# A change to a kernel

A Trainium2 kernel in raw Bass. Each change is traced through the code before it is run; then its result is given, and at the end why.

## The inputs

From the reference program:

~~~python
D_MODEL = 1024
BATCH = 1
SEQ = 512
DEPTH = 2
N_EVEN = (DEPTH + 1) // 2
N_ODD = DEPTH // 2
HG_HEADS = 4
HG_DK = 128
HG_DV = 128
HG_WIDTH = HG_HEADS * HG_DK
HG_CHUNK = 32
CV_CH = D_MODEL - HG_HEADS * HG_DV
CV_K = 31
IN_COLS = 4 * HG_WIDTH + 2 * CV_CH
POOL_WINDOWS = (2, 4, 8, 16)
POOL_GROUPS = len(POOL_WINDOWS)
POOL_CH = D_MODEL // POOL_GROUPS
MEM_LEN = 256
XA_HEADS = 4
XA_DH = D_MODEL // XA_HEADS
D_FF = -(-(8 * D_MODEL) // (3 * 256)) * 256
ALPHA = (2 * DEPTH) ** 0.25
BETA = (8 * DEPTH) ** -0.25
LN_EPS = 1e-5
RMS_EPS = 1e-6
N_A_LAYERS = DEPTH // 2
N_B_LAYERS = DEPTH - N_A_LAYERS
GLA_HEADS = 4
GLA_KEY_DIM = D_MODEL // 2
GLA_VAL_DIM = D_MODEL
GLA_HK = GLA_KEY_DIM // GLA_HEADS
GLA_HV = GLA_VAL_DIM // GLA_HEADS
GLA_GATE_RANK = 16
GLA_GATE_NORM = 16.0
GLA_CHUNK = 64
A_PROJ = 2 * GLA_KEY_DIM + 2 * GLA_VAL_DIM + GLA_GATE_RANK
SWA_HEAD_DIM = 64
SWA_Q_HEADS = D_MODEL // SWA_HEAD_DIM
SWA_GROUP = 8
SWA_KV_HEADS = SWA_Q_HEADS // SWA_GROUP
def setup_inputs(seed=0):
    out = dict(first_inputs(seed))
    for name, value in second_inputs(seed + 1).items():
        if name != "x":
            out[name + "_2"] = value
    return out
def setup_inputs(seed=0):
    import zlib
    import numpy as np
    out = dict(_drawn_inputs(seed))
    spreads = {}
    factors = {'lb_param': 4.502,
     'mem_ln_g': 8.0,
     'mem_ln_b': 3.469,
     'hg_norm_g': 8.0,
     'cv_b': 5.804,
     'cv_ln_g': 8.0,
     'cv_ln_b': 8.0,
     'pool_scale': 6.3,
     'a_onorm_2': 4.872,
     'kv_norm_2': 8.0,
     'b_sinks_2': 35.172,
     'ln_mlp_2': 3.784,
     'ln_final_2': 7.449}
    for name, (base, spread) in spreads.items():
        noise = np.random.default_rng([zlib.crc32(name.encode()), seed]).standard_normal(out[name].shape)
        drawn = base * np.exp(spread * noise) if base else spread * noise
        out[name] = __import__('jax').numpy.asarray(drawn.astype(out[name].dtype))
    for name, factor in factors.items():
        out[name] = (out[name] * factor).astype(out[name].dtype)
    return out
~~~

## The kernel

This version passes the check below. Parts that the changes do not touch are left out, as marked.

~~~python
import math
from contextlib import ExitStack
import numpy as np
import concourse.bass as bass
from concourse import mybir
F32 = mybir.dt.float32
F32R = mybir.dt.float32r
U32 = mybir.dt.uint32
ACT = mybir.ActivationFunctionType
ALU = mybir.AluOpType
AX = mybir.AxisListType
D, T, P = 1024, 512, 128
KT = D // P
TT = T // P
MEM = 256
MT = MEM // P
UNIT = 2048
FFN_CHUNKS = 2816 // 256
MLP_CHUNKS = 4096 // 256
TAPS = 31
HEADS = 4
ALPHA = 4.0 ** 0.25
# ... lines 23 to 28 stand in the diff
          ("ffn1", 3 * FFN_CHUNKS), ("glr", 1), ("gq", 2), ("gk", 2), ("gg", 4), ("gv", 4), ("go", 4),
          ("mlp0", 2 * MLP_CHUNKS), ("sk", 1), ("sv", 1), ("sq", 4), ("so", 4), ("mlp1", 2 * MLP_CHUNKS)]
UNITS = {}
N_UNITS = 0
for _name, _n in STAGES:
    UNITS[_name] = N_UNITS
# ... lines 35 to 42 left out
COL = {}
N_PARAMS = 0
for _name, _n in PARAMS:
# ... lines 46 to 52 stand in the diff
    CCOL[_name] = N_CONSTS
    N_CONSTS += _n
def rel_buckets():
    n = np.arange(128)
    large = 16 + (np.log(np.maximum(n, 1) / 16) / np.log(128 / 16) * 16).astype(np.int32)
    return np.where(n < 16, n, np.minimum(large, 31)).astype(np.int32)
def constants():
    c = np.zeros((128, N_CONSTS), np.float32)
    def put(name, a):
        c[:a.shape[0], CCOL[name]:CCOL[name] + a.shape[1]] = a
    i, j = np.arange(128)[:, None], np.arange(128)[None, :]
    put("ident", (i == j).astype(np.float32))
    put("flip", (i + j == 127).astype(np.float32))
    put("mask32", ((i <= j) & (i // 32 == j // 32)).astype(np.float32))
    put("mask64", ((i <= j) & (i // 64 == j // 64)).astype(np.float32))
# ... lines 68 to 74 stand in the diff
        dist = 255 - e
        hot[bucket[dist] if 0 <= dist < 128 else 32, e] = 1.0
    put("onehot", hot)
    return c
FILL = {}
def plan_banks():
    used, full = [0] * 8, [0] * 8
    def fill(key, bank, unit=None):
        FILL[key] = (bank, used[bank], 0, unit, full[bank] + 1, 0)
        used[bank] += 1
        full[bank] += unit is None
# ... lines 86 to 89 left out
        for key, b, unit in fills:
# ... lines 91 to 150 left out
        def step(h):
            if h < HEADS:
                fill((name, "s", h, 0), 4)
                fill((name, "s", h, 1), 5)
            if h >= 2:
                for d in range(2):
                    fill((name, "o", h - 2, d), 2 * (h % 2) + d)
            if 1 <= h <= HEADS:
                fill((name, "pT", h - 1, 0), 6)
                fill((name, "pT", h - 1, 1), 7)
# ... lines 161 to 201 left out
    pairs("g", 2), pairs("a1", 1), pairs("q", 2), token_pair("v", 0, TT)
    linear_attention("hg", HG_FILLER)
    norm("cvn")
    for l in range(2):
# ... lines 206 to 213 stand in the diff
        else:
            token_pair(FILLER["mixn1"], 0, MT)
        queries_ahead(f"xq{l}", cross(f"xa{l}"), HEADS + 2)
# ... lines 217 to 253 left out
    chunks("mlp1", False)
    norm("fin", False)
LOOP_TRIPS = {True: (FFN_CHUNKS - 1) // 2, False: (MLP_CHUNKS - 2) // 2}
# ... lines 257 to 262 stand in the diff
SO_FIRST = 13
plan_banks()
def at(i, per, c):
    return c if i is None else i * per + c
class Tally:
    def __init__(self, eng, sem):
        self.eng, self.sem, self.n, self.i, self.per = eng, sem, 0, None, 0
    def step(self, ins):
        ins.then_inc(self.sem, 1)
        self.n += 1
        return self.n
    def wait(self, n=None):
        self.eng.wait_ge(self.sem, at(self.i, self.per, self.n if n is None else n))
# ... lines 276 to 281 left out
class Seen:
    def __init__(self, eng, sems):
        self.eng, self.sems, self.n = eng, sems, {}
    def next(self, name, k=1):
        self.n[name] = self.n.get(name, 0) + k
        self.eng.wait_ge(self.sems[name], self.n[name])
    def skip(self, name, k):
        self.n[name] = self.n.get(name, 0) + k
SIGNALS = [
    "first_hi", "first_lo",
    "x_hi",
    "tile_ready",
# ... lines 294 to 299 left out
    "xn_ready",
# ... lines 301 to 303 left out
    "eb_ready", "kq_ready",
    "inter_done",
    "osq_ready", "y_ready",
# ... lines 307 to 313 stand in the diff
    "scaled",
    "kpad_ready",
    "out_ready",
]
def build(nc, x, mem, params, consts, table, w_gk2, sinks, w, out):
    scratch = nc.dram_tensor("rel_scratch", [16, 384], F32, kind="Internal").ap()
    with ExitStack() as ctx:
        def sb(stack, name, shape, dt=F32):
            return stack.enter_context(nc.sbuf_tensor(name, shape, dt))
        def new_sem(name):
            return ctx.enter_context(nc.semaphore(name))
        sem = {n: new_sem(n) for n in SIGNALS}
        first_half_loaded = new_sem("first_half_loaded")
        raw_loaded = [new_sem(f"raw_loaded{s}") for s in range(2)]
# ... lines 328 to 334 stand in the diff
        w_hi_ready, w_lo_ready, unit_used = new_sem("w_hi_ready"), new_sem("w_lo_ready"), new_sem("unit_used")
        bank_full = [new_sem(f"bank_full{b}") for b in range(8)]
        bank_free = [new_sem(f"bank_free{b}") for b in range(8)]
        act_steps, dve_steps, out_stored = new_sem("act_steps"), new_sem("dve_steps"), new_sem("out_stored")
        ones_ready = new_sem("ones_ready")
        prm = sb(ctx, "prm", [P, N_PARAMS])
        ident = sb(ctx, "ident", [P, P])
        ones = sb(ctx, "ones", [P, P])
        skb = sb(ctx, "skb", [P, 16])
        tab = sb(ctx, "tab", [33, 16])
        rtok = sb(ctx, "rtok", [P, TT])
        lbs = sb(ctx, "lbs", [P, 3, 4])
        lbm = sb(ctx, "lbm", [P, 4])
        lb0 = sb(ctx, "lb0", [P, 4])
        lb1 = sb(ctx, "lb1", [P, 4])
        rmax = sb(ctx, "rmax", [P, 2, TT])
        rsum = sb(ctx, "rsum", [P, 2, TT])
        rsnk = sb(ctx, "rsnk", [P, 2, TT])
# ... lines 353 to 362 stand in the diff
        xs = sb(ctx, "xs", [P, KT, T])
        xh = sb(ctx, "xh", [P, KT, T], F32R)
        alias = ExitStack()
        kend_hg = sb(alias, "kend_hg", [P, KT, T])[:, KT // 2:, :]
        alias.close()
        xl = sb(ctx, "xl", [P, KT, T], F32R)
        sum_x = sb(ctx, "sum_x", [P, T])
        sum_q = sb(ctx, "sum_q", [P, T])
        sq = sb(ctx, "sq", [P, 2, T])
# ... lines 372 to 392 left out
        keys, values = [mk, mk1], [mv, mv1]
        cross_mem = ExitStack()
        qf = sb(cross_mem, "qf", [P, KT, T])
        pr = sb(cross_mem, "pr", [P, 2, TT, MEM])
# ... lines 397 to 399 left out
        sil = sb(ffn_mem, "sil", [P, 2, T])
        fh = sb(ffn_mem, "fh", [P, 2, T])
        fhh = sb(ffn_mem, "fhh", [P, 2, 2, T], F32R)
# ... lines 403 to 412 stand in the diff
        mh = sb(second, "mh", [P, 2, 2, T])
        kend_gla = sb(alias, "kend_gla", [P, TT, 2 * P])[:, :, :]
        alias.close()
# ... lines 416 to 446 left out
        def bank(key):
            return banks[FILL[key][0]]
        def wait_full(eng, key, i=None):
            b, _, _, unit, n, per = FILL[key]
            if unit is None:
                eng.wait_ge(bank_full[b], at(i, per, n))
            else:
                eng.wait_ge(unit_used, at(i, per, unit + 1))
        def wait_free(eng, key, i=None):
            b, n, per = FILL[key][:3]
            if n:
                eng.wait_ge(bank_free[b], at(i, per, n))
        def wait_drained(eng, key, i=None):
            b, n, per = FILL[key][:3]
            eng.wait_ge(bank_free[b], at(i, per, n + 1))
# ... lines 462 to 467 left out
        def pair_keys(stage, n=4):
# ... lines 469 to 475 left out
        def _(sp):
            def load(s, n):
                sp.dma_start(w_raw[:, s, :], w[n, :, :]).then_inc(raw_loaded[s], 16)
            sp.dma_start(xs[:, 0:2, :], x[:, 0:2, :]).then_inc(x_loaded[0], 16)
            half = UNIT // 2
            sp.dma_start(w_raw[:, 0, 0:half], w[0, :, 0:half]).then_inc(first_half_loaded, 16)
            sp.dma_start(xs[:, 2:4, :], x[:, 2:4, :]).then_inc(x_loaded[1], 16)
            sp.dma_start(w_raw[:, 0, half:], w[0, :, half:]).then_inc(raw_loaded[0], 16)
            for c in range(2, 4):
                sp.dma_start(xs[:, 2 * c:2 * c + 2, :], x[:, 2 * c:2 * c + 2, :]).then_inc(x_loaded[c], 16)
            load(1, 1)
            with sp.Fori(1, N_UNITS // 2) as i:
                for s in range(2):
                    sp.wait_ge(w_lo_ready, i * 2 + (s - 1))
                    sp.dma_start(w_raw[:, s, :], w[bass.ds(i * 2 + s, 1), :, :].rearrange("a p n -> p (a n)"))\
                      .then_inc(raw_loaded[s], 16)
            for k in range(KT):
                sp.wait_ge(sem["out_ready"], k + 1)
                sp.dma_start(out[:, k, :], xs[:, k, :]).then_inc(out_stored, 16)
            sp.wait_ge(out_stored, 16 * KT)
        @block.gpsimd
        def _(pool):
            def const(dst, name, signal, rows=P):
                c = CCOL[name]
                pool.dma_start(dst, consts[0:rows, c:c + dict(CONSTS)[name]]).then_inc(signal, 16)
            pool.memset(ones[:, :], 1.0).then_inc(ones_ready, 1)
            pool.wait_ge(ones_ready, 1)
            pool.memset(cu[:, :, 0:TAPS - 1], 0.0).then_inc(ones_ready, 1)
            pool.dma_start(prm[:, :], params).then_inc(prm_loaded, 16)
            pool.wait_ge(x_loaded[3], 16)
            pool.dma_start(mk[:, :, :], mem).then_inc(mem_loaded, 16)
# ... lines 507 to 517 stand in the diff
            pool.wait_ge(ones_ready, 4)
            pool.dma_start(wgk[112:128, :], w_gk2).then_inc(wgk_loaded, 16)
            const(gmask[:, :], "mask64", gmask_loaded)
            const(scan64[:, :], "scan64", scan64_loaded)
            pool.wait_ge(unit_used, UNITS["mlp0"])
            const(kk[0:33, 0, 0:384], "onehot", onehot_loaded, 33)
            const(flip[:, :], "flip", flip_loaded)
# ... lines 525 to 530 left out
        def _(pe):
            seen = Seen(pe, sem)
            def mm(dst, a, b, start, stop):
                return pe.matmul(dst, a, b, start=start, stop=stop)
            def mm3(dst, a, b, start, stop):
                mm(dst, a[0], b[0], start, False)
                mm(dst, a[0], b[1], False, False)
                return mm(dst, a[1], b[0], False, stop)
            def full(ins, key):
                b, _, _, unit, _, _ = FILL[key]
                ins.then_inc(bank_full[b] if unit is None else unit_used, 1)
            def weights(c, lo, n):
                return w_hi[:, c % 2, lo:lo + n], w_lo[:, c % 2, lo:lo + n]
            def tile_ready(k):
                seen.next("tile_ready")
            def xtile(k):
                return xh[:, k, :], xl[:, k, :]
            def feature_unit(stage, j, src=xtile, n=T, ready=None):
                c = UNITS[stage] + j
                if c:
                    pe.wait_ge(w_lo_ready, c + 1)
# ... lines 552 to 560 left out
            def token_half(stage, p, half, src, tiles):
                c = UNITS[stage] + 2 * p + half
                pe.wait_ge(w_lo_ready, c + 1)
# ... lines 564 to 573 left out
                if half == 0:
                    last.then_inc(unit_used, 1)
            def layer_norm_sums(name, x_at, wait_tile, tiles=KT, all_tiles=False):
# ... lines 577 to 599 left out
            def xs_at(k):
                return xs[:, k, :]
            def residual_norm(name, keys_, all_tiles=False):
                layer_norm_sums(name, xs_at, lambda k: wait_drained(pe, keys_[k]), all_tiles=all_tiles)
# ... lines 604 to 617 left out
            def linear_attention(name, chunk, q, k, states, kend, kpad, v_at, dv, filler):
# ... lines 619 to 621 left out
                def unit(j):
# ... lines 623 to 705 left out
            def out_tiles(l, tiles):
                stage = f"xo{l}"
                c = UNITS[stage]
                if tiles[0] == 0:
                    pe.wait_ge(w_lo_ready, c + 1)
# ... lines 711 to 758 left out
            def chunks(name, ready):
# ... lines 760 to 762 left out
                def up(tag, c, i=None, ready=None):
                    for which in ("g", "u") if gate else ("u",):
                        pe.wait_ge(w_lo_ready, at(i, per, c + 1))
# ... lines 766 to 777 left out
                def down(tag, c, chunk, i=None):
                    pe.wait_ge(w_lo_ready, at(i, per, c + 1))
# ... lines 780 to 802 left out
            def first_ready(k):
                if k == 0:
                    seen.next("first_lo")
                if k == KT // 2:
                    pe.wait_ge(w_lo_ready, 1)
# ... lines 808 to 831 left out
            def mixed(j, tiles, ready=None):
                c = UNITS["mixo"] + j
                if tiles[0] == 0:
                    pe.wait_ge(w_lo_ready, c + 1)
                    for m in range(2):
                        wait_free(pe, ("mixo", j, m))
                for k in tiles:
                    if ready:
                        ready(k)
                    for m in range(2):
                        last = mm3(bank(("mixo", j, m))[:, :], weights(c, k * 256 + m * P, P), xtile(k), k == 0, k == KT - 1)
                        if k == KT - 1:
                            full(last, ("mixo", j, m))
            mixed(0, range(0, 3), tile_ready)
            layer_norm_sums("cvn", lambda k: cacc[:, k, :], lambda k: pe.wait_ge(sem["conv_ready"], k + 1), 4, all_tiles=True)
            mixed(0, range(3, 4), tile_ready)
            mixed(1, range(0, 4))
            mixed(0, range(4, KT), tile_ready)
            mixed(1, range(4, KT))
# ... lines 851 to 856 stand in the diff
                queries_ahead(f"xq{l}", cross_attention(l), HEADS + 2, tile_ready)
                out_tiles(l, range(4, KT))
                for j in range(1, 4):
                    feature_unit(f"xo{l}", j)
                residual_norm(f"xan{l}", pair_keys(f"xo{l}"))
                if l == 0:
                    filler(FILLER["xan0"])
                chunks(f"ffn{l}", tile_ready)
# ... lines 865 to 882 stand in the diff
            def first_queries(k):
                if k == 0:
                    pe.wait_ge(w_lo_ready, c + 2)
                    for m in range(2):
                        wait_free(pe, ("gq", 0, m))
                for m in range(2):
                    last = mm3(bank(("gq", 0, m))[:, :], weights(c + 1, k * 256 + m * P, P), xtile(k), k == 0, k == KT - 1)
# ... lines 890 to 921 left out
            pe.wait_ge(table_loaded, 16)
# ... lines 923 to 947 left out
            pe.wait_ge(w_lo_ready, c + 1)
# ... lines 949 to 1010 left out
            def half_unit(stage, j, m, tiles, src, ready=None):
                c = UNITS[stage] + j
                if tiles[0] == 0:
                    pe.wait_ge(w_lo_ready, c + 1)
# ... lines 1015 to 1041 left out
        def _(act):
            seen = Seen(act, sem)
            steps = Tally(act, act_steps)
            def give(ins, name):
                ins.then_inc(sem[name], 1)
            def split_hi(c, i=None, per=0):
                if c >= N_UNITS:
                    return
                act.wait_ge(raw_loaded[c % 2], at(i, 8 * per, 16 * (c // 2 + 1)))
                if c >= 2:
                    act.wait_ge(unit_used, at(i, per, c - 1))
                act.activation(w_hi[:, c % 2, :], w_raw[:, c % 2, :], ACT.Copy).then_inc(w_hi_ready, 1)
            def drain(key, dst, src, func=ACT.Copy, i=None, **kw):
                wait_full(act, key, i)
                free(act.activation(dst, src, func, **kw), key)
            def drain_pair(stage, j, dst, n=T, func=ACT.Copy, **kw):
                for m in range(2):
                    drain((stage, j, m), dst(m), bank((stage, j, m))[:, 0:n], func, **kw)
            def high(k, src, scale=None, dst=None):
                kw = {} if scale is None else {"scale": scale}
                give(act.activation((xh if dst is None else dst)[:, k, :], src, ACT.Copy, **kw), "x_hi")
# ... lines 1063 to 1066 left out
            def inverse_root(dst, name):
                steps.step(act.activation(dst, dst, ACT.Ln))
                steps.wait()
                give(act.activation(dst, dst, ACT.Exp, scale=-0.5), name)
            def mean_stats(name, n, count=T, split=None):
                if split:
                    split_hi(split)
                key = (name, "mean")
                wait_full(act, key)
                give(act.activation(mean[:, 0:count], bank(key)[:, 0:count], ACT.Copy, scale=1.0 / n), "mean_ready")
                free(act.activation(rstd[:, 0:count], bank(key)[:, 0:count], ACT.Square, scale=1.0 / n), key)
                seen.next("var_ready")
                inverse_root(rstd[:, 0:count], "rstd_ready")
# ... lines 1080 to 1086 stand in the diff
                        drain_pair(stage, j, lambda m: mk1[:, f + m, :], MEM)
                    else:
                        f = 512 * "ab".index(stage[3])
                        for t in range(MT * j):
                            drain((stage, 0, t), mv1[:, t * D + f:t * D + f + T], bank((stage, 0, t))[:, :])
                for k in range(KT):
# ... lines 1093 to 1098 stand in the diff
                    seen.next("zn_ready")
                    give(act.activation(xs[:, k, :], xs[:, k, :], ACT.Identity, scale=col(f"{param}_g{l}", k),
                                        bias=col(f"{param}_b{l}", k)), "xn_ready")
                    then(k)
            def behind(name):
                if name == "ffnn1":
                    return UNITS["gq"]
                return UNITS[FILLER[name]] + 1 if name in FILLER else None
            xn_made = [0]
            def own_xn():
                xn_made[0] += 1
                act.wait_ge(sem["xn_ready"], xn_made[0])
            def high_of_xs(k):
                own_xn()
                high(k, xs[:, k, :])
            def residual(keys, c0, n_units, norm, n=D, first=0, gain=None):
                for j in range(n_units):
                    if j >= first:
                        split_hi(c0 + j + 1)
                    for m in range(2):
                        k = 2 * j + m
                        wait_drained(act, keys[k])
# ... lines 1121 to 1131 left out
            def chunks(name, final_squares=True):
# ... lines 1133 to 1137 left out
                def up(tag, c, chunk, i=None):
                    if not (gate and tag == "first"):
                        split_hi(c + 1, i, per)
                    if gate:
                        for m in range(2):
                            key = (name, tag, "g", m)
                            drain(key, sil[:, m, :], bank(key)[:, :], ACT.Silu, i)
# ... lines 1145 to 1171 left out
            def linear_attention(name, chunk, b_, eb, kend, kpad, scale, dv, out_tile, filler, last_values, before_last=None):
# ... lines 1173 to 1180 left out
                def unit(j):
                    if filler:
# ... lines 1183 to 1187 left out
                        else:
                            for t in range(MT * (jj % 2)):
                                f = t * D + jj // 2 * T
                                drain((stage, jj // 2, t), mv[:, f:f + T], bank((stage, jj // 2, t))[:, :])
# ... lines 1192 to 1201 left out
                for h in range(HEADS):
# ... lines 1203 to 1219 left out
                    for d in range(dv):
                        drain((name, "o", h, d), out_tile(h, d), bank((name, "o", h, d))[:, :])
# ... lines 1222 to 1242 left out
            def cross_attention(l):
                name = f"xa{l}"
                def step(h):
                    if h >= 2:
                        key = (name, "pT", h - 2, 0)
                        drain(key, pT[:, h % 2, 0, :], bank(key)[:, :])
                    if h < HEADS:
                        seen.next("rowmax_ready")
                        for t in range(TT):
                            key = (name, "s", h, t // 2)
                            last = act.activation(pr[:, h % 2, t, :], bank(key)[:, (t % 2) * MEM:(t % 2 + 1) * MEM], ACT.Exp,
                                                  bias=rmax[:, h % 2, t:t + 1], accum_out=rsum[:, h % 2, t:t + 1])
                            if t % 2:
                                free(last, key)
                    if h >= 2:
                        for d in range(2):
                            key = (name, "o", h - 2, d)
                            wait_full(act, key)
                            high(2 * (h - 2) + d, bank(key)[:, :])
# ... lines 1262 to 1265 left out
            for half in range(2):
                a = slice(half * UNIT // 2, (half + 1) * UNIT // 2)
                act.wait_ge(raw_loaded[0] if half else first_half_loaded, 16)
                act.activation(w_hi[:, 0, a], w_raw[:, 0, a], ACT.Copy).then_inc(w_hi_ready if half else sem["first_hi"], 1)
# ... lines 1270 to 1307 left out
            steps.wait()
# ... lines 1309 to 1313 left out
            def values_out():
                for t in range(TT):
                    drain(("v", 0, t), hv[:, t, :], bank(("v", 0, t))[:, :])
# ... lines 1317 to 1325 left out
            for k in range(4):
                seen.next("zn_ready")
                steps.step(act.activation(cacc[:, k, :], cacc[:, k, :], ACT.Silu, scale=col("cv_g", k), bias=col("cv_lb", k)))
                steps.wait()
                high(4 + k, cacc[:, k, :])
            residual(pair_keys("mixo"), UNITS["mixo"], 4, None, first=1)
            for l in range(2):
# ... lines 1333 to 1336 left out
                queries_ahead(lambda j: j and split_hi(UNITS[f"xq{l}"] + j + 1),
                              lambda j: drain_pair(f"xq{l}", j, lambda m: qf[:, 2 * j + m, :], scale=0.0625),
                              cross_attention(l), HEADS + 2)
                residual(pair_keys(f"xo{l}"), UNITS[f"xo{l}"], 4, f"xan{l}")
                stage = FILLER.get(f"xan{l}")
                apply_norm("xa", l, high_of_xs, UNITS[stage or f"ffn{l}"], stage)
                act.preload_act_table_set("silu_and_others")
                chunks(f"ffn{l}")
# ... lines 1345 to 1365 stand in the diff
                square(k, xs[:, k, :])
            apply_norm("ffn", 1, first_rms, None)
            split_hi(UNITS["gq"] + 1)
            rms_stats("r0")
            split_hi(UNITS["gq"] + 2)
            for h in range(HEADS):
# ... lines 1372 to 1377 left out
                steps.wait()
                steps.step(act.activation(t, t, ACT.Exp, scale=-1.0))
                steps.wait()
# ... lines 1381 to 1391 left out
            def gated_values_out(p):
                for t in range(TT):
                    key = ("gv", p, t)
                    drain(key, gv[:, t, p * T:(p + 1) * T], bank(key)[:, :], scale=rtok[:, t:t + 1])
# ... lines 1396 to 1408 left out
            def drain_bias(m):
                key = ("bias", m)
                drain(key, bias[:, 2 * m:2 * m + 2, :], bank(key)[:, :].rearrange("p (h k) -> p h k", h=2), scale=-1.0)
# ... lines 1412 to 1421 left out
            def swa(it):
                if it >= 2:
                    lo = P if it % 2 == 0 else 0
                    for j in range(2):
                        key = ("swa", "pT", it - 2, j)
                        drain(key, spT[:, it % 2, j, lo:T], bank(key)[:, lo:T])
# ... lines 1428 to 1449 left out
            drain(("svT", 0), vt[:, :], bank(("svT", 0))[:, :])
# ... lines 1451 to 1457 left out
        def _(dve):
# ... lines 1459 to 1461 left out
            def give(ins, name):
                ins.then_inc(sem[name], 1)
                made[name] = made.get(name, 0) + 1
            def own(name):
                dve.wait_ge(sem[name], made[name])
            def split_lo(c, i=None, per=0):
                if c >= N_UNITS:
                    return
                dve.wait_ge(w_hi_ready, at(i, per, c + 1))
                dve.tensor_tensor(w_lo[:, c % 2, :], w_raw[:, c % 2, :], w_hi[:, c % 2, :].bitcast(F32), ALU.subtract)\
                   .then_inc(w_lo_ready, 1)
            def rest(k, src, gain=None, hi=None, lo=None):
                h, l = (xh if hi is None else hi)[:, k, :].bitcast(F32), (xl if lo is None else lo)[:, k, :]
                seen.next("x_hi")
                if gain is None:
                    return dve.tensor_tensor(l, src, h, ALU.subtract)
                return dve.scalar_tensor_tensor(l, src, gain, h, ALU.mult, ALU.subtract)
# ... lines 1479 to 1492 left out
            def xs_at(k):
# ... lines 1494 to 1502 left out
            def sums_behind(k, keys, has_mean):
                last = KT - SUMMED - 1
                for j in (k - 1, k) if k == last else (k - 1,):
                    if 1 <= j and k <= last:
                        wait_drained(dve, keys[j])
                        add_to_sums(j, has_mean, xs_at)
            def add(k, key, alpha=None, i=None):
# ... lines 1510 to 1514 left out
            def variance(name, n, count=T):
# ... lines 1516 to 1519 left out
                free(dve.scalar_tensor_tensor(r, bank(key)[:, 0:count], 1.0 / n, r, ALU.mult, ALU.subtract), key)
                wait_drained(dve, key)
                give(dve.tensor_scalar(r, r, 0.0, LN_EPS, ALU.max, ALU.add), "var_ready")
# ... lines 1523 to 1529 stand in the diff
                seen.next("mean_ready")
                centre(0)
                variance(name, n)
                for k in range(1, 4):
                    centre(k)
                if stage:
# ... lines 1536 to 1547 stand in the diff
                        split_lo(unit + 1)
                then(tiles - 1)
                if unit is not None and split_behind is None:
                    split_lo(unit + 3 if stage else unit + 1)
            def rest_of_xs(k):
                seen.skip("xn_ready", 1)
                give(rest(k, xs[:, k, :]), "tile_ready")
            def scale_residual():
# ... lines 1556 to 1558 left out
                steps.wait()
            def late_rest(gain, l):
                for k in range(KT):
                    give(rest(k, xs[:, k, :], col(f"{gain}_g{l}", k)), "tile_ready")
            def chunks(name, has_mean):
# ... lines 1564 to 1610 left out
                keys = last_down_keys(name)
# ... lines 1612 to 1615 left out
            def conv_taps(pair):
                done = [0, 0]
                for j in range(TAPS):
                    for m in range(2):
# ... lines 1620 to 1624 left out
                        else:
                            dve.wait_ge(dve_steps, done[m])
                            ins = dve.scalar_tensor_tensor(a, u, wj, a, ALU.mult, ALU.add)
# ... lines 1628 to 1637 left out
            def linear_attention(name, chunk, q, k, b_, eb, kend, mask, states, dv, out_tile, gate_at, gain_at, filler, after_first=None, before_last=None):
# ... lines 1639 to 1642 left out
                def prepare(h):
# ... lines 1644 to 1648 left out
                    steps.wait()
# ... lines 1650 to 1652 left out
                def unit(j):
# ... lines 1654 to 1656 left out
                def state_steps(h, t):
# ... lines 1658 to 1661 left out
                    for c in range(n):
# ... lines 1663 to 1669 left out
                        else:
                            ins = dve.scalar_tensor_tensor(to, states[:, (i % slots) * w_:(i % slots + 1) * w_],
# ... lines 1672 to 1675 left out
                        else:
                            steps.step(ins)
                            steps.wait()
                def normed(h):
                    seen.next("rstd_ready")
                    for d in range(dv):
                        o = out_tile(h, d)
                        steps.step(dve.tensor_tensor(o, o, rstd[:, :], ALU.mult))
                        steps.wait()
# ... lines 1685 to 1687 left out
                        give(rest(dv * h + d, out_tile(h, d)), "tile_ready")
# ... lines 1689 to 1731 left out
            def cross_attention(l):
                name = f"xa{l}"
                def step(h, unit=None):
                    if 2 <= h < HEADS + 2:
                        key = (name, "pT", h - 2, 1)
                        wait_full(dve, key)
                        free(dve.tensor_copy(pT[:, h % 2, 1, :], bank(key)[:, :]), key)
                    if 1 <= h <= HEADS:
                        g = h - 1
                        wait_drained(dve, (name, "s", g, 1))
                        wait_drained(dve, (name, "s", g, 0))
                        steps.step(dve.reciprocal(rinv[:, g % 2, :], rsum[:, g % 2, :]))
                        steps.wait()
                        for t in range(TT):
                            p_ = pr[:, g % 2, t, :]
                            last = dve.tensor_scalar(p_, p_, rinv[:, g % 2, t:t + 1], None, ALU.mult)
                        give(last, "p_ready")
                    if unit is not None:
                        split_lo(unit)
                    if h < HEADS:
                        for g in range(2):
                            key = (name, "s", h, g)
                            wait_full(dve, key)
                            m = rmax[:, h % 2, 2 * g:2 * g + 2]
                            last = dve.reduce_max(m, bank(key)[:, :].rearrange("p (t n) -> p t n", t=2), AX.X)
                        steps.step(last)
                        steps.wait()
                        m = rmax[:, h % 2, :]
                        give(dve.tensor_scalar(m, m, -1.0, None, ALU.mult), "rowmax_ready")
                    if h >= 3:
                        for d in range(2):
                            key = (name, "o", h - 3, d)
                            wait_full(dve, key)
                            free(rest(2 * (h - 3) + d, bank(key)[:, :]), key)
                return step
            for k in range(2):
                give(rest(k, xs[:, k, :]), "tile_ready")
            for half, ready in ((slice(0, UNIT // 2), "first_lo"), (slice(UNIT // 2, UNIT), None)):
# ... lines 1770 to 1773 left out
                dve.tensor_tensor(w_lo[:, 0, half], w_raw[:, 0, half], w_hi[:, 0, half].bitcast(F32), ALU.subtract)\
                   .then_inc(sem[ready] if ready else w_lo_ready, 1)
                if ready:
                    for k in range(2, 4):
                        give(rest(k, xs[:, k, :]), "tile_ready")
            for k in range(4, KT):
                give(rest(k, xs[:, k, :]), "tile_ready")
# ... lines 1781 to 1783 left out
            steps.wait()
            steps.step(dve.tensor_tensor(lbm[:, :], lbm[:, :], lbp[:, 2, :], ALU.max))
            steps.wait()
# ... lines 1787 to 1789 left out
            steps.wait()
            steps.step(dve.tensor_tensor(lbm[:, :], lbm[:, :], lbs[:, 2, :], ALU.add))
            steps.wait()
            steps.step(dve.reciprocal(lbm[:, :], lbm[:, :]))
            steps.wait()
            steps.step(dve.tensor_tensor(lb0[:, :], lbs[:, 0, :], lbm[:, :], ALU.mult))
            steps.wait()
# ... lines 1797 to 1839 left out
            steps.wait()
# ... lines 1841 to 1867 left out
            for l in range(2):
                stage = FILLER[f"mixn{l}"]
                normalise(f"mixn{l}", D, xs_at, KT, rest_of_xs, UNITS[stage], stage)
                step = cross_attention(l)
                split_lo(UNITS[f"xq{l}"] + 2)
                for h in range(HEADS + 3):
                    step(h, UNITS[f"xq{l}"] + 3 + h if h < 2 else None)
                residual(pair_keys(f"xo{l}"), UNITS[f"xo{l}"], 4, True, ALPHA)
                stage = FILLER.get(f"xan{l}")
# ... lines 1877 to 1928 stand in the diff
                add_to_sums(k, False, xs_at)
            normalise("ffnn1", D, xs_at, KT, first_rms, UNITS["glr"], split_behind=2)
            split_lo(UNITS["gq"] + 1)
            mean_square(("r0", "sq"), D)
# ... lines 1933 to 2006 left out
            dve.wait_ge(sinks_loaded, 16)
            steps.step(dve.tensor_scalar(nskb[:, :], skb[:, :], -1.0, None, ALU.mult))
            steps.wait()
            for m in range(8):
                wait_drained(dve, ("bias", m))
            def swa(it):
                if 1 <= it <= SWA_ITEMS:
                    g = it - 1
                    for j in range(2):
# ... lines 2016 to 2018 left out
                        steps.wait()
                        steps.step(dve.reciprocal(d_, d_))
                        steps.wait()
# ... lines 2022 to 2106 left out
    return np.concatenate([out[name] for name, _ in STAGES])
# ... lines 2108 to 2116 left out
    return np.concatenate([v[name].reshape(n, P) for name, n in PARAMS]).T
# ... lines 2118 to 2141 left out
~~~

## The check

Each version is built for the chip and then run in the instruction-level simulator with its race detector on. The run must end, and the outputs must be finite and agree with the reference within bounds. A version can fail by a data race, a semaphore race, a deadlock, NaN or inf, wrong values, a read of memory that it has not written, or a refusal by the build. The simulator fills memory that was never written with NaN and refuses most reads of bytes that still belong to an earlier tile.

## Change 1, to the kernel above

~~~diff
--- before.py
+++ after.py
@@ -23,6 +23,7 @@
 LN_EPS, RMS_EPS = 1e-5, 1e-6
 NEG = -1e30
 POOL_W = (2, 4, 8, 16)
+BAND = P + max(POOL_W)
 STAGES = [("ag0", 1), ("a0", 1), ("ag1", 1), ("f", 2), ("g", 2), ("a1", 1), ("q", 2), ("v", 2),
           ("mk0", 4), ("mv0", 4), ("mixo", 4), ("mk1a", 2), ("xq0", 4), ("xo0", 4), ("mk1b", 2),
           ("ffn0", 3 * FFN_CHUNKS), ("mv1a", 2), ("pool", 1), ("mv1b", 2), ("xq1", 4), ("xo1", 4),
@@ -46,7 +47,7 @@
     COL[_name] = N_PARAMS
     N_PARAMS += _n
 CONSTS = [("ident", 128), ("flip", 128), ("mask32", 128), ("mask64", 128), ("scan32", 512), ("scan64", 512),
-          ("invpos", 16), ("onehot", 384)]
+          ("window", 2 * 4 * 144), ("onehot", 384)]
 CCOL = {}
 N_CONSTS = 0
 for _name, _n in CONSTS:
@@ -68,7 +69,11 @@
     t = np.arange(512)
     put("scan32", np.broadcast_to((t % 32 != 0).astype(np.float32), (128, 512)))
     put("scan64", np.broadcast_to((t % 64 != 0).astype(np.float32), (128, 512)))
-    put("invpos", np.broadcast_to((1.0 / np.arange(1, 17)).astype(np.float32), (128, 16)))
+    i, j = np.arange(128)[:, None], np.arange(BAND)[None, :]
+    inside = [(i <= j) & (j < i + width) for width in POOL_W]
+    put("window", np.concatenate(
+        [near / np.float32(width) - (i == j) for near, width in zip(inside, POOL_W)]
+        + [near / np.minimum(j + 1, width).astype(np.float32) - (i == j) for near, width in zip(inside, POOL_W)], axis=1))
     hot = np.zeros((33, 384), np.float32)
     bucket = rel_buckets()
     for e in range(384):
@@ -206,8 +211,17 @@
         if l == 0:
             pairs("mixo", 4)
         else:
-            for m in range(KT):
-                fill(("pool", 0, m), (4 + m) % 8, UNITS["pool"] if m == KT - 1 else None)
+            def pool_values(g):
+                for half in range(2):
+                    fill(("pool", "z", g, half), 2 * ((g + 1) % 2) + half, UNITS["pool"] if 2 * g + half == KT - 1 else None)
+            def pool_means(g):
+                for m in (2 * g, 2 * g + 1):
+                    fill(("pool", 0, m), (6 + m) % 4 + 4)
+            pool_values(0)
+            for g in range(4):
+                if g < 3:
+                    pool_values(g + 1)
+                pool_means(g)
         norm(f"mixn{l}")
         if l == 0:
             pairs(FILLER["mixn0"], 2)
@@ -257,6 +271,7 @@
 FILLER = {"mixn0": "mk1a", "xan0": "mk1b", "ffnn0": "mv1a", "mixn1": "mv1b"}
 SUMMED = 2
 QUERIES_BEHIND = 2
+POOL_TILES = 5 * KT
 HG_FILLER = [("mk0", j) for j in range(4)] + [("mv0", j) for j in range(4)]
 SWA_ITEMS = 16
 SWA_QUERIES = range(12)
@@ -307,7 +322,6 @@
     "conv_ready",
     "rowmax_ready", "p_ready",
     "hh_ready", "h_ready", "hf_ready",
-    "pool_ready",
     "z_ready", "lsig_ready",
     "e_ready",
     "gate_ready",
@@ -328,7 +342,7 @@
         x_loaded = [new_sem(f"x_loaded{s}") for s in range(4)]
         mem_loaded, prm_loaded, ident_loaded = new_sem("mem_loaded"), new_sem("prm_loaded"), new_sem("ident_loaded")
         scan32_loaded, hmask_loaded = new_sem("scan32_loaded"), new_sem("hmask_loaded")
-        invpos_loaded, sinks_loaded, table_loaded = new_sem("invpos_loaded"), new_sem("sinks_loaded"), new_sem("table_loaded")
+        window_loaded, sinks_loaded, table_loaded = new_sem("window_loaded"), new_sem("sinks_loaded"), new_sem("table_loaded")
         wgk_loaded, scan64_loaded, gmask_loaded = new_sem("wgk_loaded"), new_sem("scan64_loaded"), new_sem("gmask_loaded")
         onehot_loaded, vec_stored, hankel_loaded = new_sem("onehot_loaded"), new_sem("vec_stored"), new_sem("hankel_loaded")
         flip_loaded = new_sem("flip_loaded")
@@ -353,10 +367,8 @@
         rinv = sb(ctx, "rinv", [P, 2, TT])
         hdec = sb(ctx, "hdec", [P, 2, 16])
         hmask = gmask = flip = sb(ctx, "mask", [P, P])
-        PAD = 16
-        invpos = sb(ctx, "invpos", [P, PAD])
         nskb = sb(ctx, "nskb", [P, 16])
-        sb(ctx, "row_pad", [P, 104])
+        sb(ctx, "row_pad", [P, 120])
         w_raw = sb(ctx, "w_raw", [P, 2, UNIT])
         w_hi = sb(ctx, "w_hi", [P, 2, UNIT], F32R)
         w_lo = sb(ctx, "w_lo", [P, 2, UNIT], F32R)
@@ -403,10 +415,9 @@
         fhl = sb(ffn_mem, "fhl", [P, 2, 2, T], F32R)
         ffn_mem.close()
         pool_mem = ExitStack()
-        pp = sb(pool_mem, "pp", [P, KT, T])
-        pa = sb(pool_mem, "pa", [P, KT, PAD + T])
-        pb = sb(pool_mem, "pb", [P, 2, PAD + T])
-        ptmp = sb(pool_mem, "ptmp", [P, 2, PAD])
+        zt = sb(pool_mem, "zt", [P, 4, TT, 2 * P])
+        sb(pool_mem, "pool_pad", [P, KT, T])
+        window = sb(pool_mem, "window", [P, 2, 4, BAND])
         pool_mem.close()
         first.close()
         second = ExitStack()
@@ -507,11 +518,12 @@
             const(sum_q[:, :], "scan32", scan32_loaded)
             const(hmask[:, :], "mask32", hmask_loaded)
             const(ident[:, :], "ident", ident_loaded)
-            const(invpos[:, :], "invpos", invpos_loaded)
             pool.dma_start(skb[:, :], sinks.partition_broadcast(P)).then_inc(sinks_loaded, 16)
             pool.wait_ge(ones_ready, 2)
             pool.memset(tab[32:33, :], NEG).then_inc(ones_ready, 1)
             pool.dma_start(tab[0:32, :], table[0:32, :]).then_inc(table_loaded, 16)
+            pool.wait_ge(unit_used, UNITS["xq0"])
+            const(window[:, :, :, :].rearrange("p a g t -> p (a g t)"), "window", window_loaded)
             pool.wait_ge(unit_used, UNITS["glr"])
             pool.wait_ge(ones_ready, 3)
             pool.memset(wgk[96:128, :], 0.0).then_inc(ones_ready, 1)
@@ -851,6 +863,36 @@
             for j in range(2, 4):
                 feature_unit("mixo", j)
             residual_norm("mixn0", pair_keys("mixo"))
+            def pool_values(g):
+                c = UNITS["pool"]
+                if g == 0:
+                    pe.wait_ge(w_lo_ready, c + 1)
+                for half in range(2):
+                    wait_free(pe, ("pool", "z", g, half))
+                for k in range(2):
+                    tile_ready(2 * g + k)
+                    h, l_ = xtile(2 * g + k)
+                    for half in range(2):
+                        key = ("pool", "z", g, half)
+                        for s in range(2):
+                            a = slice((2 * half + s) * P, (2 * half + s + 1) * P)
+                            last = mm3(bank(key)[:, s * 256:(s + 1) * 256], (h[:, a], l_[:, a]),
+                                       weights(c, (2 * g + k) * 256, 256), k == 0 and s == 0, k == 1 and s == 1)
+                        if k == 1:
+                            full(last, key)
+            def pool_means(g):
+                for half in range(2):
+                    wait_drained(pe, ("pool", "z", g, half))
+                for m in range(2):
+                    key = ("pool", 0, 2 * g + m)
+                    wait_free(pe, key)
+                    for t in range(TT):
+                        last = mm(bank(key)[:, t * P:(t + 1) * P], zt[:, g, t, m * P:(m + 1) * P],
+                                  window[:, 1 if t == 0 else 0, g, 0:P], True, t == 0)
+                        if t:
+                            last = mm(bank(key)[:, t * P:t * P + BAND - P], zt[:, g, t - 1, m * P:(m + 1) * P],
+                                      window[:, 0, g, P:BAND], False, True)
+                    full(last, key)
             for l in range(2):
                 filler(FILLER[f"mixn{l}"])
                 wait_drained(pe, ("mv0", 1, 1) if l == 0 else ("mk1b", 1, 1))
@@ -865,18 +907,13 @@
                 residual_norm(f"ffnn{l}", last_down_keys(f"ffn{l}"))
                 if l == 0:
                     filler(FILLER["ffnn0"])
-                    c = UNITS["pool"]
-                    pe.wait_ge(w_lo_ready, c + 1)
-                    for m in range(KT):
-                        g = m // 2
-                        if m % 2 == 0:
-                            seen.next("tile_ready", 2)
-                        wait_free(pe, ("pool", 0, m))
-                        for k in range(2):
-                            last = mm3(bank(("pool", 0, m))[:, :], weights(c, (2 * g + k) * 256 + (m % 2) * P, P),
-                                       xtile(2 * g + k), k == 0, k == 1)
-                        full(last, ("pool", 0, m))
-                    residual_norm("mixn1", [("pool", 0, m) for m in range(KT)], all_tiles=True)
+                    pool_values(0)
+                    pe.wait_ge(window_loaded, 16)
+                    for g in range(4):
+                        if g < 3:
+                            pool_values(g + 1)
+                        pool_means(g)
+                    residual_norm("mixn1", [("pool", 0, m) for m in range(KT)])
             c = UNITS["glr"]
             pe.wait_ge(w_lo_ready, c + 1)
             wait_free(pe, ("glr", 0, 0))
@@ -1080,7 +1117,7 @@
             def rms_stats(name):
                 wait_drained(act, (name, "sq"))
                 inverse_root(rstd[:, :], "rstd_ready")
-            def apply_norm(param, l, then, n, stage=None):
+            def apply_norm(param, l, then, n, stage=None, between=None):
                 def copy_out(j):
                     if stage[:2] == "mk":
                         f = 4 * "ab".index(stage[3]) + 2 * j
@@ -1093,6 +1130,8 @@
                     if stage is None:
                         if k == 4 and n is not None:
                             split_hi(n + 1)
+                    elif between:
+                        between(k, copy_out)
                     elif k in (1, 4):
                         copy_out(k // 3)
                         split_hi(n + 2 + k // 3)
@@ -1345,21 +1384,45 @@
                 act.preload_act_table_set("natural_log_exp_and_others")
                 mean_stats(f"ffnn{l}", D, split=behind(f"ffnn{l}"))
                 if l == 0:
-                    def pool_input(k):
-                        own_xn()
-                        give(act.activation(pa[:, k, PAD:], xs[:, k, :], ACT.Copy), "x_hi")
-                        if k >= 2 and k % 2 == 0:
-                            pooled(k // 2 - 1)
-                    def pooled(g):
-                        for k in (2 * g, 2 * g + 1):
-                            seen.next("pool_ready")
-                            high(k, pp[:, k, :])
-                            give(act.activation(xs[:, k, :], xs[:, k, :], ACT.Copy, scale=ALPHA), "scaled")
-                    apply_norm("ffn", 0, pool_input, UNITS[FILLER["ffnn0"]], FILLER["ffnn0"])
-                    pooled(3)
-                    for k in range(KT):
+                    n = UNITS[FILLER["ffnn0"]] + 2
+                    seen.skip("tile_ready", POOL_TILES)
+                    def values_out(g):
+                        for half in range(2):
+                            key = ("pool", "z", g, half)
+                            drain(key, zt[:, g, 2 * half:2 * half + 2, :],
+                                  bank(key)[:, :].rearrange("p (t n) -> p t n", t=2))
+                    def scaled(k):
+                        seen.next("tile_ready")
+                        give(act.activation(xs[:, k, :], xs[:, k, :], ACT.Copy, scale=ALPHA), "scaled")
+                    def pool_square(k):
                         wait_drained(act, ("pool", 0, k))
                         square(k, xs[:, k, :])
+                    def between(k, copy_out):
+                        if k == 2:
+                            split_hi(n)
+                        if k == 4:
+                            copy_out(1)
+                            values_out(0)
+                        if k == 6:
+                            values_out(1)
+                    apply_norm("ffn", 0, high_of_xs, n - 2, FILLER["ffnn0"], between)
+                    split_hi(n + 1)
+                    scaled(0)
+                    scaled(1)
+                    values_out(2)
+                    scaled(2)
+                    scaled(3)
+                    pool_square(0)
+                    pool_square(1)
+                    values_out(3)
+                    scaled(4)
+                    scaled(5)
+                    pool_square(2)
+                    pool_square(3)
+                    scaled(6)
+                    scaled(7)
+                    for k in range(4, KT):
+                        pool_square(k)
             def first_rms(k):
                 own_xn()
                 high(k, xs[:, k, :], col("mix2_g0", k))
@@ -1523,7 +1586,7 @@
             def mean_square(key, n):
                 wait_full(dve, key)
                 free(dve.tensor_scalar(rstd[:, :], bank(key)[:, :], 1.0 / n, RMS_EPS, ALU.mult, ALU.add), key)
-            def normalise(name, n, x_at, tiles, then, unit=None, stage=None, split_behind=None):
+            def normalise(name, n, x_at, tiles, then, unit=None, stage=None, split_behind=None, split_ahead=None):
                 centred = {}
                 def centre(k):
                     centred[k] = steps.step(dve.tensor_tensor(x_at(k), x_at(k), mean[:, :], ALU.subtract))
@@ -1536,12 +1599,14 @@
                     split_lo(unit + 1)
                 seen.next("rstd_ready")
                 for k in range(tiles):
-                    if stage and k == 2:
+                    if stage and k == 2 and split_ahead is None:
                         split_lo(unit + 2)
                     steps.wait(centred[k])
                     give(dve.tensor_tensor(x_at(k), x_at(k), rstd[:, :], ALU.mult), "zn_ready")
                     if k + 4 < tiles:
                         centre(k + 4)
+                    if k == split_ahead:
+                        split_lo(unit + 2)
                     if k:
                         then(k - 1)
                     if k == split_behind:
@@ -1877,52 +1942,14 @@
                 normalise(f"xan{l}", D, xs_at, KT, rest_of_xs, UNITS[stage or f"ffn{l}"], stage)
                 chunks(f"ffn{l}", True)
                 if l == 0:
-                    dve.memset(pa[:, :, 0:PAD], 0.0)
-                    steps.step(dve.memset(pb[:, :, 0:PAD], 0.0))
-                    dve.wait_ge(invpos_loaded, 16)
-                    def pool(k):
-                        seen.skip("xn_ready", 1)
-                        seen.next("x_hi")
-                        if k % 2 == 0:
-                            if k:
-                                pooled(k // 2 - 1)
-                            return
-                        g = k // 2
-                        width = POOL_W[g]
-                        a, b = pa[:, 2 * g:2 * g + 2, :], pb[:, :, :]
-                        if width >= 8:
-                            for m in range(2):
-                                steps.step(dve.tensor_tensor_scan(b[:, m, PAD:], ones[:, 0:1].broadcast_to([P, T]), a[:, m, PAD:],
-                                                                  0.0, ALU.mult, ALU.add))
-                            steps.wait()
-                            steps.step(dve.tensor_tensor(a[:, :, PAD:], b[:, :, PAD:], b[:, :, PAD - width:PAD + T - width],
-                                                         ALU.subtract))
-                        shift = 1
-                        while width < 8 and shift < width:
-                            steps.wait()
-                            steps.step(dve.tensor_tensor(b[:, :, PAD:], a[:, :, PAD:], a[:, :, PAD - shift:PAD + T - shift], ALU.add))
-                            a, b = b, a
-                            shift *= 2
-                        steps.wait()
-                        steps.step(dve.tensor_tensor(ptmp[:, :, 0:width], a[:, :, PAD:PAD + width],
-                                                     invpos[:, 0:width].unsqueeze(1).broadcast_to([P, 2, width]), ALU.mult))
-                        steps.step(dve.scalar_tensor_tensor(pp[:, 2 * g:2 * g + 2, :], a[:, :, PAD:], 1.0 / width,
-                                                            xs[:, 2 * g:2 * g + 2, :], ALU.mult, ALU.subtract))
-                        steps.wait()
-                        for k in (2 * g, 2 * g + 1):
-                            give(dve.tensor_tensor(pp[:, k, 0:width], ptmp[:, k % 2, 0:width], xs[:, k, 0:width], ALU.subtract), "pool_ready")
-                    def pooled(g):
-                        for k in (2 * g, 2 * g + 1):
-                            give(rest(k, pp[:, k, :]), "tile_ready")
-                    normalise("ffnn0", D, xs_at, KT, pool, UNITS[FILLER["ffnn0"]], FILLER["ffnn0"])
-                    pooled(3)
+                    normalise("ffnn0", D, xs_at, KT, rest_of_xs, UNITS[FILLER["ffnn0"]], FILLER["ffnn0"], split_ahead=3)
                     keys = [("pool", 0, m) for m in range(KT)]
                     for k in range(KT):
                         seen.next("scaled")
                         wait_full(dve, keys[k])
                         free(dve.scalar_tensor_tensor(xs[:, k, :], bank(keys[k])[:, :], col("pool_s", k), xs[:, k, :],
                                                       ALU.mult, ALU.add), keys[k])
-                        sums_behind(k, keys, False)
+                        sums_behind(k, keys, True)
             def first_rms(k):
                 seen.skip("xn_ready", 1)
                 give(rest(k, xs[:, k, :], col("mix2_g0", k)), "tile_ready")
~~~

### Trace

1. The diff in order.
 - `BAND` = 144. `CONSTS` swaps "invpos" (16) for "window" (1152), and `constants()` builds it.
 - The plan puts `("pool","z",g,half)` in banks 0-3 and the pool outputs in banks 4-7.
 - `POOL_TILES` = 40. `pool_ready` and `invpos_loaded` go, and `window_loaded` comes.
 - `invpos` goes and `row_pad` grows. `pp/pa/pb/ptmp` become `zt`, `pool_pad`, `window`.
 - The Pool queue loads `window` after `unit_used >= UNITS["xq0"]`.
 - PE gets `pool_values` and `pool_means`. The mixn1 norm drops `all_tiles`.
 - ACT gets `between`, `values_out`, `scaled`, `pool_square`.
 - DVE gets `split_ahead`, loses the pooling code, and passes `True` to `sums_behind`.

2. Constants. Eight arrays of [128,144] give 1152 = 2*4*144 columns, matching the entry and the flattened `window`. Float32 minus a bool array is legal numpy. Entry (i,j) is 1/width for i <= j < i+width, minus 1 on the diagonal. Variant 1 divides by min(j+1,width), which is right for the first tokens only, and `1 if t == 0 else 0` selects it only there.

3. Is the new algebra equal? The old code projected (mean - x), and projection commutes with a mean over tokens. `pool_values` takes stationary x[:, 128 tokens] and moving weights at `(2*g+k)*256`, giving [tokens, 256]. `pool_means` takes stationary `zt[:, g, t, m*P:...]` and moving window, giving [features, tokens]. The previous tile feeds columns t*128 to t*128+15 through window columns 128:144. Width 16 reaches back 15 tokens, so 16 columns cover it. The values agree.

4. PSUM bits for z. Only k=0, s=0 has start. That clears the whole bank, per the Trainium skill's page on PSUM, so s=1, k=0 (columns 256:512) overwrites and k=1 adds in both halves. For the means, start is True for every t. At t=1 it clears bits while the data in columns 0:128 stays, and the 16-column matmul then adds onto columns just written. At t=3 the same holds. No earlier column is accumulated again, so the repeated clear does no harm.

5. Bank order. The plan gives z0 in 2,3; z1 in 0,1; means0 in 6,7; z2 in 2,3; means1 in 4,5; z3 in 0,1; means2 in 6,7; means3 in 4,5. PE runs the same order. z3 half 1 (2*3+1 = 7) carries the unit, so `full` raises `unit_used`, and `wait_full` waits pool+1. It is the last read of the weights. z2 reuses banks 2,3 behind `wait_free`.

6. Space. `row_pad` 120 replaces 104+16. The pool stack goes from 4096+4224+1056+32 = 9408 floats to 4096+4096+1152 = 9344, so it shrinks. `zt` covers offsets 0-4095 and `window` starts at 8192.

7. Does the early `window` load strike live cross attention or FFN data? qf is 4096 and pr 2048. pT is indexed [2,2,512], 2048 more if it sits in this stack, for 8192. The shown FFN tensors are 1024+1024+2048+2048 = 6144. The stack lines 397-399 are left out, but the 4096-float pad lands exactly at 8192. Older tenants precede mixn0, whose filler supplies the last units before xq0. PE reads after `pe.wait_ge(window_loaded, 16)`.

8. Who used the `zt` bytes? sil, fh and fhh from ffn0. ACT writes after `wait_full` on z, and PE filled z after its down matmuls and after DVE's `tile_ready`. On the next use, qf is drained only after later PE work behind `pool_means`. PE reads of `zt` wait in `wait_drained(pe, ("pool","z",g,half))`.

9. Operands. `zt` and `window` are both float32, and z uses F32R on both sides. The drain pairs [P,2,256] with [P,2,256].

10. Weight handshakes. The filler is mv1a = u, pool = u+2, mv1b = u+3. ACT does `split_hi(n)` with n = u+2 at k=2, needing `unit_used >= u+1`. DVE does `split_lo(unit + 2)` after `centre(7)` at k=3, with zn 0..3 already given, so ACT reaches its k=2 split first. Then ACT `split_hi(n + 1)` = u+3 meets DVE's final `split_lo(unit+3)`. No unit is missed or doubled.

11. Walk for a deadlock. At ACT k=4, `copy_out(1)` frees the filler banks, then `values_out(0)` needs tiles 0,1. DVE gives those at k=1,2, then the pool low weights at k=3. `values_out(1)` at k=6 needs tiles 2,3, given by DVE k=4 from x_hi of ACT k=3. DVE needs nothing later from ACT there, so both advance.

12. Does `scaled` wait for the right count? ACT skips 40, so `scaled(0)` waits 41. Visible groups of eight are the first x tiles, mixo inputs, mixn0 and xan0: 32. If that were all, the count would stop at 40 and hang. The inputs include `mem_ln_g`, and `normalise`, `high` and `rest` carry `count`, `dst`, `hi`, `lo` arguments fit for a normalised memory of KT tiles, making 40. That code is left out, so the fifth group is likely but unproved. With 40, `scaled(k)` follows DVE's read of xs[k] and ACT's own `own_xn`.

13. Squares and sums. DVE k=0,1 need scaled 0,1 and means0. DVE k=2 needs scaled(2) and means1, then adds sum 1, needing squares 0,1; ACT issues both after scaled 3. DVE k=3 frees pool 3, then waits square 2; ACT does `values_out(3)` first, which needs PE z3 behind means1 and banks 0,1 drained at ACT k=6. None of that needs DVE's sum. DVE k=5 adds 4 and 5; squares 4,5 follow scaled 6,7, which depend only on finished tiles. Two alternating sq slots fit this order; `square`'s body is left out.

14. The mixn1 sums. `sums_behind(k, keys, True)` pairs with `all_tiles=False`, as the FFN's True residual does. `sum_x` was last read for ffnn0, and DVE has since passed that variance.

15. Removed waits. The `invpos_loaded` and pa/pb waits guarded only removed buffers. x_hi in this part falls from 16 to 8 on both sides. PE still consumes eight `tile_ready`.

16. Weighing. No shown line breaks an order or a value. The riskiest new access is ACT's in-place scaling of xs[k], closed by `seen.next("tile_ready")` if five groups precede it. Next is the early window load, closed by its offset past the cross-attention and FFN tenants and, for the older tenants, by its wait for `unit_used >= UNITS["xq0"]`. The forecast is a pass, with the hidden tile count the main way to a hang.

Verdict before the run: it passes the check (chance of passing: 84 in 100).

### Result

The version deadlocked.

~~~text
DeadlockException: Deadlock detected!
simulate(): machine quiescent with 17 timeline(s) still parked — deadlock:
  core 0 I-10385: parked on SemWait { wait: SyncWait { sync_type: semaphore, id: 135, ant_name: Some("scaled"), wait_mode: sem_ge_imm, wait_value: Some(1), wait_reg: None }, receive_overhead_ns: 11 }
  core 0 I-119: parked on SemWait { wait: SyncWait { sync_type: semaphore, id: 162, ant_name: Some("unit_used"), wait_mode: sem_ge_imm, wait_value: Some(115), wait_reg: None }, receive_overhead_ns: 8 }
  core 0 I-12159: parked on SemWait { wait: SyncWait { sync_type: semaphore, id: 161, ant_name: Some("w_lo_ready"), wait_mode: sem_ge_reg, wait_value: None, wait_reg: Some("SP_tmp_64") }, receive_overhead_ns: 0 }
  core 0 I-3073: parked on SemWait { wait: SyncWait { sync_type: semaphore, id: 173, ant_name: Some("bank_free2"), wait_mode: sem_ge_imm, wait_value: Some(32), wait_reg: None }, receive_overhead_ns: 12 }
  core 0 I-8069: parked on SemWait { wait: SyncWait { sync_type: semaphore, id: 103, ant_name: Some("tile_ready"), wait_mode: sem_ge_imm, wait_value: Some(41), wait_reg: None }, receive_overhead_ns: 8 }
[cut]
~~~

## Trying a fix

Step 12 names the fault: `POOL_TILES = 5 * KT` skips 40, hence `tile_ready` 41 in `scaled(0)`. DVE's wait on `scaled` 1 follows all ffnn0 tiles, so the total is 40, without a fifth earlier group. The repair must skip 32; the constant alone does so.

~~~diff
--- before.py
+++ after.py
@@ -272,5 +272,5 @@
 SUMMED = 2
 QUERIES_BEHIND = 2
-POOL_TILES = 5 * KT
+POOL_TILES = 4 * KT
 HG_FILLER = [("mk0", j) for j in range(4)] + [("mv0", j) for j in range(4)]
 SWA_ITEMS = 16
~~~

With 32 skipped, `scaled(k)` waits for 33 + k, the increment that follows DVE's read of `xs[:, k, :]` for tile k, and the last wait is the 40 that exists. In-place scaling stays ordered, and no space or other count changes. The remaining risk is a second fault in code never reached before: the slots behind `square`, whose body is left out, or the mixn1 sums. The visible order of both fits, so a pass is likely. Chance of passing: 88 in 100.

The patched version passed the check.

The hang showed that `tile_ready` had not reached 41 with all ffnn0 tiles given, and the pass shows that it reaches 40, so no fifth group precedes the ffnn0 tiles. The pass also shows that the squares and the mixn1 sums, which the hang had kept from running, hold in the simulator; the patched version was not run on a chip. The patch cures the fault: each `scaled(k)` still waits for DVE's read of its tile. It gives up no overlap and no part of the change, and no other printed constant needs mending.

## Why change 1 failed

The deciding rule is in the code: a counted wait must not ask for an increment that its producer makes only after a signal that the waiting engine gives behind that wait. The increment after those of ffnn0 is made in mixn1, which DVE reaches behind its loop over `seen.next("scaled")`. Before the change ACT scaled a tile only after `seen.next("pool_ready")`, a signal raised after DVE's reads of that tile, so it needed no skip. A chip would hang too: the Trainium skill's page on debugging hangs names unsatisfiable semaphore waits as a cause.

The trace in hindsight. Step 12 went wrong. It raised the hang itself, then closed the gap with "making 40". It assumed a fifth group because the inputs include `mem_ln_g` and because of the arguments `count`, `dst`, `hi` and `lo`. It also misplaced one of them: `count` belongs to `mean_stats` and `variance`, and the printed `normalise` has no such argument. Those arguments show that other buffers can be handled, not that `tile_ready` is raised for them. The omitted memory lines could not be read, but the printed signals and PE waits fitted four groups of eight, and no printed line showed a fifth. The evidence favoured the hang, so 84 was too high.

Step 11 was right as far as k=6, where the circle has not begun. Step 13 took the `scaled` waits as passed and inherited the error, and so did step 16, although it named this count as the main way to a hang. Its second risk, the early `window` load, is unchanged in the patched version, and the check did not object to it there.

To carry over. When a change adds a `seen.skip` with a constant, count every earlier increment and check that no wait after it needs one that the producer makes only after a signal that the waiting engine gives behind that wait. Do not invent a hidden group to make the constant fit.
